# Two-layer block: gated recurrences, retention, convolutional feed-forward, RMS norms

A Trainium2 kernel in Tile, and a series of changes to it. Each change is traced through the code, then its result is given.

The kernel keeps the activations transposed, as eight `x` tiles of 128 features by 512 tokens, and runs two layers and a final RMS norm over them. Every product with `win`, `wout`, `wup` or `wdn` goes through `mm3`, which takes both operands split into a high and a low float32r part and accumulates three matmuls in one PSUM bank. These weights arrive over the sync queue into `raw`, are split by Scalar and Vector into `wh` and `wl`, and results leave PSUM through Vector or Scalar. `mixers` computes a gated linear attention with a block hierarchy, a retention branch and a linear recurrent unit, and `ffn` works through four groups of hidden tiles. Semaphores and slots come from the framework, which tracks reads and writes of each tile; PSUM is divided into five `mm` slots and three `sm` slots.

## The inputs

The reference program's inputs, by name, type and shape:

~~~text
x: float32 [1, 512, 1024]
norm1_w: float32 [2, 1024]
w_in: float32 [2, 1024, 3072]
lru_conv_w: float32 [2, 4, 512]
lru_conv_b: float32 [2, 512]
lru_wa: float32 [2, 8, 64, 64]
lru_ba: float32 [2, 512]
lru_wx: float32 [2, 8, 64, 64]
lru_bx: float32 [2, 512]
lru_lambda: float32 [2, 512]
ret_norm_w: float32 [2, 256]
hg_lower_bounds: float32 [2, 256]
hg_norm_w: float32 [2, 256]
w_out: float32 [2, 1024, 1024]
norm2_w: float32 [2, 1024]
ffn_w_up: float32 [2, 1024, 5632]
ffn_conv_w: float32 [2, 3, 5632]
ffn_conv_b: float32 [2, 5632]
ffn_w_down: float32 [2, 2816, 1024]
final_norm_w: float32 [1024]
~~~

## The kernel

This version passes the check below.

~~~python
from contextlib import ExitStack
import concourse.bass as bass
import concourse.tile as tile
from concourse import mybir
from concourse._compat import with_exitstack
F32 = mybir.dt.float32
F32R = mybir.dt.float32r
U8 = mybir.dt.uint8
AF = mybir.ActivationFunctionType
ALU = mybir.AluOpType
PSUM = bass.MemoryType.PSUM
S = 512
D = 1024
DEPTH = 2
KD = D // 128
NC = S // 128
NU = 22
GROUPS = [6, 6, 5, 5]
LEVELS = [1, 2, 4, 8, 16, 32, 64]
EPS = 1e-6
PCOLS = {}
_o = 0
for _n, _w in (
    ("n1", 8), ("n2", 8), ("lcw", 16), ("lcb", 4), ("lba", 4), ("lbx", 4), ("lam", 4),
    ("rnw", 2), ("hnw", 2), ("lb", 2), ("fcw", 132), ("fcb", 44),
):
    PCOLS[_n] = _o
    _o += _w
PL = _o
CCOLS = {}
_o = 0
for _n, _w in (
    ("ident", 128), ("tri", 128), ("kdec", 16), ("hind", 2), ("hmean", 2), ("dmean", 1), ("eps", 1),
    ("cos", S), ("sin", S), ("G0", S), ("G1", S), ("mask", 448),
):
    CCOLS[_n] = (_o, _w)
    _o += _w
CW = _o
CSMALL = CCOLS["cos"][0]
WIN = (
    [("f", 2304), ("f", 2048), ("v", 2560, 0), ("v", 2560, 1), ("f", 2432), ("f", 2176)]
    + [("f", 1024), ("f", 1280), ("v", 1536, 0), ("v", 1536, 1), ("f", 1152), ("f", 1408)]
    + [("f", 128 * j) for j in range(4)]
    + [("f", 1792), ("f", 1920), ("f", 2816), ("f", 2944)]
    + [("f", 512 + 128 * j) for j in range(4)]
)
@with_exitstack
def kernel_body(ctx, tc, x_in, win, wout, wup, wdn, lruw, params, consts, out):
    nc = tc.nc
    V, A, G, T = nc.vector, nc.scalar, nc.gpsimd, nc.tensor
    const = ctx.enter_context(tc.tile_pool(name="const", bufs=1))
    xpool = ctx.enter_context(tc.tile_pool(name="xp", bufs=1))
    xwpool = ctx.enter_context(tc.tile_pool(name="xwp", bufs=1))
    rpool = ctx.enter_context(tc.tile_pool(name="rp", bufs=1))
    rawp = ctx.enter_context(tc.tile_pool(name="raw", bufs=3))
    wp = ctx.enter_context(tc.tile_pool(name="wp", bufs=4))
    mm_ps = ctx.enter_context(tc.tile_pool(name="mm", bufs=5, space=PSUM))
    sm_ps = ctx.enter_context(tc.tile_pool(name="sm", bufs=3, space=PSUM))
    prm = const.tile([128, DEPTH * PL + 8], F32, name="prm")
    nc.scalar.dma_start(out=prm, in_=params)
    x = []
    for k in range(KD):
        t = xpool.tile([128, S], F32, name=f"x{k}")
        nc.scalar.dma_start(out=t, in_=x_in[:, k, :])
        x.append(t)
    csm = const.tile([128, CSMALL], F32, name="csm")
    nc.scalar.dma_start(out=csm, in_=consts[:, 0:CSMALL])
    msk = const.tile([128, len(LEVELS), 64], U8, name="msk")
    mskf = rpool.tile([128, len(LEVELS) * 64], F32, name="sq")
    nc.scalar.dma_start(out=mskf, in_=consts[:, CW - len(LEVELS) * 64:CW])
    V.tensor_copy(out=msk.rearrange("p i r -> p (i r)"), in_=mskf)
    cbig = const.tile([128, 4 * S], F32, name="cbig")
    nc.scalar.dma_start(out=cbig, in_=consts[:, CSMALL:CSMALL + 4 * S])
    def cc(name):
        o, w = CCOLS[name]
        return csm[:, o:o + w] if o < CSMALL else cbig[:, o - CSMALL:o - CSMALL + w]
    ident, tri, kdec = cc("ident"), cc("tri"), cc("kdec")
    hind, hmean, dmean, eps = cc("hind"), cc("hmean"), cc("dmean"), cc("eps")
    gtab = [cc("G0"), cc("G1")]
    def pc(l, name, j=0, n=1):
        o = l * PL + PCOLS[name] + j
        return prm[:, o:o + n]
    def load_w(src):
        w = src.shape[1]
        raw = rawp.tile([128, 1024], F32, name="raw")
        nc.sync.dma_start(out=raw[:, :w], in_=src)
        wh = wp.tile([128, 1024], F32R, name="wh")
        wl = wp.tile([128, 1024], F32R, name="wl")
        A.activation(out=wh[:, :w], in_=raw[:, :w], func=AF.Copy)
        V.tensor_tensor(out=wl[:, :w], in0=raw[:, :w], in1=wh[:, :w].bitcast(F32), op=ALU.subtract)
        return wh, wl
    def mm3(ps, ah, al, bh, bl, start, stop):
        T.matmul(out=ps, lhsT=ah, rhs=bh, start=start, stop=False)
        T.matmul(out=ps, lhsT=ah, rhs=bl, start=False, stop=False)
        T.matmul(out=ps, lhsT=al, rhs=bh, start=False, stop=stop)
    def rms_cols(ssq, name):
        ps = sm_ps.tile([128, NC], F32, name=f"{name}_ps", tag="sm")
        for c in range(NC):
            T.matmul(out=ps[:, c:c + 1], lhsT=ssq[:, c * 128:(c + 1) * 128], rhs=dmean)
        sd = rpool.tile([128, NC], F32, name="sd")
        A.activation(out=sd, in_=ps, func=AF.Sqrt, bias=eps)
        rc = rpool.tile([128, NC], F32, name="rc")
        V.reciprocal(out=rc, in_=sd)
        rps = sm_ps.tile([128, S], F32, name=f"{name}_rps", tag="sm")
        for c in range(NC):
            T.matmul(out=rps[:, c * 128:(c + 1) * 128], lhsT=rc[:, c:c + 1].to_broadcast([128, 128]), rhs=ident)
        rb = rpool.tile([128, S], F32, name="rb")
        A.activation(out=rb, in_=rps, func=AF.Copy)
        return rc, rb
    def norm(nw, name):
        xh, xl = [], []
        ssq = rpool.tile([128, S], F32, name="ssq")
        for k in range(KD):
            h = xwpool.tile([128, S], F32R, name=f"xh{k}")
            lo = xwpool.tile([128, S], F32R, name=f"xl{k}")
            A.activation(out=h, in_=x[k], func=AF.Copy, scale=nw(k))
            V.scalar_tensor_tensor(out=lo, in0=x[k], scalar=nw(k), in1=h.bitcast(F32),
                                   op0=ALU.mult, op1=ALU.subtract)
            xh.append(h)
            xl.append(lo)
            add_sq(ssq, k)
        rc, rb = rms_cols(ssq, name)
        return xh, xl, rc, rb
    def add_sq(ssq, k):
        if k == 0:
            A.activation(out=ssq, in_=x[0], func=AF.Square)
        else:
            sq = rpool.tile([128, S], F32, name="sq")
            A.activation(out=sq, in_=x[k], func=AF.Square)
            G.tensor_tensor(out=ssq, in0=ssq, in1=sq, op=ALU.add)
    lamc = const.tile([128, DEPTH, 4, 3], F32, name="lamc")
    lbc = const.tile([128, DEPTH, 2, 2], F32, name="lbc")
    def setup_small():
        tp = rpool
        for l in range(DEPTH):
            lam = pc(l, "lam", 0, 4)
            ab = tp.tile([128, 4], F32, name="sp_ab")
            V.tensor_scalar(out=ab, in0=lam, scalar1=-1.0, scalar2=None, op0=ALU.mult)
            rl = tp.tile([128, 4], F32, name="sp_rl")
            V.tensor_scalar(out=rl, in0=ab, scalar1=0.0, scalar2=None, op0=ALU.max)
            V.tensor_tensor(out=ab, in0=ab, in1=lam, op=ALU.max)
            e = tp.tile([128, 4], F32, name="sp_e")
            A.activation(out=e, in_=ab, func=AF.Exp, scale=-1.0)
            z = tp.tile([128, 4], F32, name="sp_z")
            V.tensor_scalar(out=z, in0=e, scalar1=2.0, scalar2=None, op0=ALU.add)
            V.reciprocal(out=z, in_=z)
            V.tensor_tensor(out=z, in0=z, in1=e, op=ALU.mult)
            z2 = tp.tile([128, 4], F32, name="sp_z2")
            V.tensor_tensor(out=z2, in0=z, in1=z, op=ALU.mult)
            s = tp.tile([128, 4], F32, name="sp_s")
            V.tensor_scalar(out=s, in0=z2, scalar1=1.0 / 17.0, scalar2=1.0 / 15.0, op0=ALU.mult, op1=ALU.add)
            for d in (13, 11, 9, 7, 5, 3, 1):
                V.tensor_tensor(out=s, in0=s, in1=z2, op=ALU.mult)
                V.tensor_scalar(out=s, in0=s, scalar1=1.0 / d, scalar2=None, op0=ALU.add)
            V.tensor_tensor(out=s, in0=s, in1=z, op=ALU.mult)
            V.scalar_tensor_tensor(out=s, in0=s, scalar=2.0, in1=rl, op0=ALU.mult, op1=ALU.add)
            for i, f in enumerate((-8.0, -16.0, 8.0)):
                V.tensor_scalar(out=lamc[:, l, :, i], in0=s, scalar1=f, scalar2=None, op0=ALU.mult)
        p0, p1 = pc(0, "lb", 0, 2), pc(1, "lb", 0, 2)
        mx = tp.tile([128, 2], F32, name="sm_m")
        V.tensor_tensor(out=mx, in0=p0, in1=p1, op=ALU.max)
        ex = tp.tile([128, 2, 2], F32, name="sm_e")
        V.tensor_tensor(out=ex[:, 0, :], in0=p0, in1=mx, op=ALU.subtract)
        V.tensor_tensor(out=ex[:, 1, :], in0=p1, in1=mx, op=ALU.subtract)
        A.activation(out=ex, in_=ex, func=AF.Exp)
        V.tensor_tensor(out=mx, in0=ex[:, 0, :], in1=ex[:, 1, :], op=ALU.add)
        V.reciprocal(out=mx, in_=mx)
        for l in range(DEPTH):
            V.tensor_tensor(out=ex[:, l, :], in0=ex[:, l, :], in1=mx, op=ALU.mult)
        V.tensor_tensor(out=ex[:, 1, :], in0=ex[:, 0, :], in1=ex[:, 1, :], op=ALU.add)
        for l in (1, 0):
            V.tensor_tensor(out=lbc[:, l, :, 0], in0=ex[:, l, :], in1=ex[:, 0, :], op=ALU.subtract)
            V.tensor_scalar(out=lbc[:, l, :, 1], in0=lbc[:, l, :, 0], scalar1=-1.0, scalar2=1.0,
                            op0=ALU.mult, op1=ALU.add)
    def mixers(l, xh, xl, rc, rb):
        ms = ExitStack()
        mp = ms.enter_context(tc.tile_pool(name=f"mix{l}", bufs=2, reuse_waits="tile"))
        wsrc = iter(range(len(WIN)))
        lw = mp.tile([128, 2, 4, 128], F32, name="lw", bufs=1)
        nc.sync.dma_start(out=lw, in_=lruw[l])
        def proj():
            wh, wl = load_w(win[l, next(wsrc)])
            ps = mm_ps.tile([128, S], F32, name="pps", tag="mm")
            for k in range(KD):
                sl = slice(k * 128, (k + 1) * 128)
                mm3(ps, wh[:, sl], wl[:, sl], xh[k], xl[k], k == 0, k == KD - 1)
            return ps
        def evac(name, **kw):
            ps = proj()
            t = mp.tile([128, S], F32, name=name, **kw)
            V.tensor_tensor(out=t, in0=ps, in1=rb, op=ALU.mult)
            return t
        def proj_v(name):
            ws = [load_w(win[l, next(wsrc)]) for _ in range(2)]
            v = mp.tile([128, NC, 256], F32, name=name, bufs=1)
            for c in range(NC):
                ps = mm_ps.tile([128, 256], F32, name="vps", tag="mm")
                ts = slice(c * 128, (c + 1) * 128)
                for k in range(KD):
                    wh, wl = ws[k // 4]
                    sl = slice((k % 4) * 256, (k % 4 + 1) * 256)
                    mm3(ps, xh[k][:, ts], xl[k][:, ts], wh[:, sl], wl[:, sl], k == 0, k == KD - 1)
                A.activation(out=v[:, c, :], in_=ps, func=AF.Copy, scale=rc[:, c:c + 1])
            return v
        def head_norm(src, name):
            sq = mp.tile([128, S], F32, name="sq", bufs=1)
            A.activation(out=sq, in_=src, func=AF.Square)
            ps = sm_ps.tile([128, NC, 2], F32, name=f"{name}_ps", tag="sm")
            for c in range(NC):
                T.matmul(out=ps[:, c, :], lhsT=sq[:, c * 128:(c + 1) * 128], rhs=hmean)
            sd = mp.tile([128, NC, 2], F32, name="hn_sd")
            A.activation(out=sd, in_=ps, func=AF.Sqrt, bias=eps)
            hc = mp.tile([128, NC, 2], F32, name="hn_rc")
            V.reciprocal(out=hc, in_=sd)
            rps = sm_ps.tile([128, S], F32, name=f"{name}_rps", tag="sm")
            for c in range(NC):
                for h in range(2):
                    T.matmul(out=rps[64 * h:64 * h + 64, c * 128:(c + 1) * 128],
                             lhsT=hc[:, c, h:h + 1].to_broadcast([128, 64]), rhs=ident, skip_group_check=True)
            return rps
        def split_y(pool, src, name):
            h = pool.tile([128, S], F32R, name=f"{name}h", bufs=1)
            lo = pool.tile([128, S], F32R, name=f"{name}l", bufs=1)
            A.activation(out=h, in_=src, func=AF.Copy)
            V.tensor_tensor(out=lo, in0=src, in1=h.bitcast(F32), op=ALU.subtract)
            return h, lo
        def gated(on, nw, name):
            g = evac("ev", bufs=3)
            A.activation(out=g, in_=g, func=AF.Silu)
            V.scalar_tensor_tensor(out=g, in0=on, scalar=nw, in1=g, op0=ALU.mult, op1=ALU.mult)
            return split_y(mp, g, name)
        hp = ExitStack()
        hpool = hp.enter_context(tc.tile_pool(name=f"hg{l}", bufs=1, reuse_waits="tile"))
        def level(kt, qp, st, i, s):
            nb = 64 // s
            pl = sm_ps.tile([128, NC, 2, 64], F32, name="hg_pl", tag="sm")
            for c in range(NC):
                rhs = qp[:, :, c * 128:(c + 1) * 128].rearrange("p h (b t s) -> p h b t s", t=2, s=s)[:, :, :, 1, :]
                T.matmul(out=pl[:, c].rearrange("p h (b s) -> p h b s", s=s),
                         lhsT=kt[:, c * 128:(c + 1) * 128], rhs=rhs)
            V.copy_predicated(
                out=st.rearrange("p g (b t s) -> p g b t s", t=2, s=s)[:, :, :, 1, :],
                mask=msk[:, i, :].rearrange("p (b s) -> p b s", s=s).unsqueeze(1).to_broadcast([128, NC * 2, nb, s]),
                data=pl.rearrange("p c h (b s) -> p (c h) b s", s=s),
            )
        def extend(kt, qp, p, s):
            nb = S // (2 * s)
            pv = p[:, 0:2 * nb].rearrange("p (b t) -> p b t", t=2)
            kl = kt.rearrange("p (b t s) -> p b t s", t=2, s=s)[:, :, 0, :]
            G.tensor_tensor(out=kl, in0=kl, in1=pv[:, :, 1:2].to_broadcast([128, nb, s]), op=ALU.mult)
            qr = qp.rearrange("p h (b t s) -> p h b t s", t=2, s=s)[:, :, :, 1, :]
            V.tensor_tensor(out=qr, in0=qr,
                            in1=pv[:, :, 0].unsqueeze(1).unsqueeze(3).to_broadcast([128, 2, nb, s]), op=ALU.mult)
            p2 = hpool.tile([128, S // 2], F32, name="hg_p", bufs=2)
            V.tensor_tensor(out=p2[:, 0:nb], in0=pv[:, :, 0], in1=pv[:, :, 1], op=ALU.mult)
            return p2
        hv = None
        hon = []
        for ft in range(2):
            fp = evac("ev", bufs=3)
            f = hpool.tile([128, S], F32, name="hg_f", bufs=2)
            kt = hpool.tile([128, S], F32, name="hg_k", bufs=2)
            lb, olb = lbc[:, l, ft, 0:1], lbc[:, l, ft, 1:2]
            A.activation(out=f, in_=fp, func=AF.Sigmoid)
            A.activation(out=kt, in_=fp, func=AF.Sigmoid, scale=-1.0)
            V.tensor_scalar(out=f, in0=f, scalar1=olb, scalar2=lb, op0=ALU.mult, op1=ALU.add)
            V.tensor_scalar(out=kt, in0=kt, scalar1=olb, scalar2=None, op0=ALU.mult)
            q = evac("ev", bufs=3)
            A.activation(out=q, in_=q, func=AF.Silu)
            qk = mp.tile([128, S], F32, name="sq", bufs=1)
            G.tensor_tensor(out=qk, in0=q, in1=kt, op=ALU.mult)
            qp = hpool.tile([128, 2, S], F32, name="hg_qp")
            G.memset(qp, 0.0)
            for h in range(2):
                hs = slice(64 * h, 64 * h + 64)
                V.tensor_tensor(out=qp[hs, h, :], in0=q[hs, :], in1=f[hs, :], op=ALU.mult)
            dps = sm_ps.tile([128, NC, 2], F32, name="hg_dps", tag="sm")
            for c in range(NC):
                T.matmul(out=dps[:, c, :], lhsT=qk[:, c * 128:(c + 1) * 128], rhs=hind)
            st = hpool.tile([128, NC * 2, 128], F32, name="hg_st")
            V.tensor_tensor(out=st, in0=dps.rearrange("p c h -> p (c h)").unsqueeze(2).to_broadcast([128, NC * 2, 128]),
                            in1=ident.unsqueeze(1).to_broadcast([128, NC * 2, 128]), op=ALU.mult)
            if hv is None:
                hv = proj_v("hg_v")
            p = f
            for i, s in enumerate(LEVELS):
                level(kt, qp, st, i, s)
                p = extend(kt, qp, p, s)
            ps = sm_ps.tile([128, 2, 2, 128], F32, name="hg_p128", tag="sm")
            for j in range(2):
                c = 2 * j
                T.matmul(out=ps[:, j], lhsT=kt[:, c * 128:(c + 1) * 128], rhs=qp[:, :, (c + 1) * 128:(c + 2) * 128])
            s128 = hpool.tile([128, 2, 2, 128], F32, name="hg_s128")
            A.activation(out=s128, in_=ps, func=AF.Copy)
            p = extend(kt, qp, p, 128)
            s256 = []
            for m in range(2):
                ps = sm_ps.tile([128, 2, 256], F32, name="hg_p256", tag="sm")
                T.matmul(out=ps, lhsT=kt[:, m * 128:(m + 1) * 128], rhs=qp[:, :, 256:512])
                t = hpool.tile([128, 2, 256], F32, name=f"hg_s256_{m}")
                A.activation(out=t, in_=ps, func=AF.Copy)
                s256.append(t)
            ops = sm_ps.tile([128, S], F32, name="hg_o", tag="sm")
            def pv(c, n0, n1, sc, start):
                for h in range(2):
                    d0 = (2 * ft + h) * 64
                    T.matmul(out=ops[64 * h:64 * h + 64, n0:n1], lhsT=hv[:, c, d0:d0 + 64], rhs=sc(h),
                             start=start, stop=False, skip_group_check=True)
            pv(0, 256, 512, lambda h: s256[0][:, h, :], True)
            pv(1, 256, 512, lambda h: s256[1][:, h, :], False)
            pv(0, 128, 256, lambda h: s128[:, 0, h, :], False)
            pv(2, 384, 512, lambda h: s128[:, 1, h, :], False)
            for c in range(NC):
                pv(c, c * 128, (c + 1) * 128, lambda h: st[:, 2 * c + h, :], False)
            o = mp.tile([128, S], F32, name="hg_on")
            A.activation(out=o, in_=ops, func=AF.Copy)
            rps = head_norm(o, "hgn")
            V.tensor_tensor(out=o, in0=o, in1=rps, op=ALU.mult)
            hon.append(o)
        hp.close()
        lp = ExitStack()
        lpool = lp.enter_context(tc.tile_pool(name=f"lr{l}", bufs=1, reuse_waits="tile"))
        def rope(name):
            a = evac("ev", bufs=3)
            sw = mp.tile([128, S], F32, name="rp_s", bufs=1)
            for b in range(4):
                src = (b ^ 1) * 32
                nc.sync.dma_start(out=sw[b * 32:(b + 1) * 32, :], in_=a[src:src + 32, :])
            r = mp.tile([128, S], F32, name=name)
            V.tensor_tensor(out=r, in0=a, in1=cc("cos"), op=ALU.mult)
            G.tensor_tensor(out=sw, in0=sw, in1=cc("sin"), op=ALU.mult)
            V.tensor_tensor(out=r, in0=r, in1=sw, op=ALU.add)
            return r
        rv = None
        ron = []
        for ft in range(2):
            rq = rope("rq")
            rk = rope("rk")
            if rv is None:
                rv = proj_v("rv")
            ops = sm_ps.tile([128, S], F32, name="rt_o", tag="sm")
            for m in range(NC):
                n = S - 128 * m
                sts = []
                for h in range(2):
                    hd = 2 * ft + h
                    hs = slice(64 * h, 64 * h + 64)
                    ps = sm_ps.tile([128, S], F32, name="rt_ps", tag="sm")
                    T.matmul(out=ps[:, :n], lhsT=rk[hs, m * 128:(m + 1) * 128], rhs=rq[hs, m * 128:S])
                    st = mp.tile([128, S], F32, name="rt_st", bufs=3)
                    kd = kdec[:, hd * NC + m:hd * NC + m + 1]
                    V.scalar_tensor_tensor(out=st[:, 0:128], in0=ps[:, 0:128], scalar=kd, in1=tri,
                                           op0=ALU.mult, op1=ALU.mult)
                    if n > 128:
                        A.activation(out=st[:, 128:n], in_=ps[:, 128:n], func=AF.Copy, scale=kd)
                    sts.append(st)
                for h in range(2):
                    d0 = (2 * ft + h) * 64
                    T.matmul(out=ops[64 * h:64 * h + 64, m * 128:S], lhsT=rv[:, m, d0:d0 + 64], rhs=sts[h][:, :n],
                             start=m == 0, stop=False, skip_group_check=True)
            o = mp.tile([128, S], F32, name="rt_on")
            V.tensor_tensor(out=o, in0=ops, in1=gtab[ft], op=ALU.mult)
            rps = head_norm(o, "rtn")
            V.tensor_tensor(out=o, in0=o, in1=rps, op=ALU.mult)
            ron.append(o)
        hl = []
        for j in range(4):
            xr = evac("ev", bufs=3)
            xc = lpool.tile([128, S], F32, name="lr_xc")
            A.activation(out=xc, in_=xr, func=AF.Identity, scale=pc(l, "lcw", 3 * 4 + j), bias=pc(l, "lcb", j))
            for d in (1, 2, 3):
                V.scalar_tensor_tensor(out=xc[:, d:], in0=xr[:, :S - d], scalar=pc(l, "lcw", (3 - d) * 4 + j),
                                       in1=xc[:, d:], op0=ALU.mult, op1=ALU.add)
            gates = []
            for w, b in ((0, "lba"), (1, "lbx")):
                ps = sm_ps.tile([128, S], F32, name="lr_ps", tag="sm")
                T.matmul(out=ps, lhsT=lw[:, w, j, :], rhs=xc)
                g = lpool.tile([128, S], F32, name=f"lr_g{w}")
                A.activation(out=g, in_=ps, func=AF.Sigmoid, bias=pc(l, b, j))
                gates.append(g)
            r, ig = gates
            G.tensor_tensor(out=ig, in0=ig, in1=xc, op=ALU.mult)
            a = lpool.tile([128, S], F32, name="lr_a")
            a2 = lpool.tile([128, S], F32, name="lr_a2")
            A.activation(out=a, in_=r, func=AF.Exp, scale=lamc[:, l, j, 0:1])
            A.activation(out=a2, in_=r, func=AF.Exp, scale=lamc[:, l, j, 1:2])
            A.activation(out=r, in_=r, func=AF.Tanh, scale=lamc[:, l, j, 2:3])
            V.scalar_tensor_tensor(out=a2, in0=a2, scalar=1.0, in1=r, op0=ALU.add, op1=ALU.mult)
            A.activation(out=a2, in_=a2, func=AF.Sqrt)
            G.tensor_tensor(out=a2, in0=a2, in1=ig, op=ALU.mult)
            h = mp.tile([128, S], F32, name="lr_h", bufs=4)
            V.tensor_tensor_scan(out=h, data0=a, data1=a2, initial=0.0, op0=ALU.mult, op1=ALU.add)
            hl.append(h)
        yr = [gated(ron[ft], pc(l, "rnw", ft), f"yr{ft}") for ft in range(2)]
        yh = [gated(hon[ft], pc(l, "hnw", ft), f"yh{ft}") for ft in range(2)]
        yl = []
        for j in range(4):
            g = evac("ev", bufs=3)
            A.activation(out=g, in_=g, func=AF.Gelu_apprx_tanh)
            V.tensor_tensor(out=g, in0=g, in1=hl[j], op=ALU.mult)
            yl.append(split_y(lpool, g, f"yl{j}"))
        y = yl + yr + yh
        order = [4, 5, 6, 7, 0, 1, 2, 3]
        for m in range(KD):
            wh, wl = load_w(wout[l, m])
            ps = mm_ps.tile([128, S], F32, name="ops", tag="mm")
            for i, k in enumerate(order):
                sl = slice(k * 128, (k + 1) * 128)
                mm3(ps, wh[:, sl], wl[:, sl], y[k][0], y[k][1], i == 0, i == KD - 1)
            V.tensor_tensor(out=x[m], in0=x[m], in1=ps, op=ALU.add)
        lp.close()
        ms.close()
    def ffn(l, xh, xl, rb):
        fs = ExitStack()
        fp = fs.enter_context(tc.tile_pool(name=f"ffn{l}", bufs=2, reuse_waits="tile"))
        starts = [sum(GROUPS[:i]) for i in range(len(GROUPS))]
        g_t = {}
        def conv_up(t, name):
            wh, wl = load_w(wup[l, t])
            ps = mm_ps.tile([128, S], F32, name="ups", tag="mm")
            for k in range(KD):
                sl = slice(k * 128, (k + 1) * 128)
                mm3(ps, wh[:, sl], wl[:, sl], xh[k], xl[k], k == 0, k == KD - 1)
            hs = fp.tile([128, S], F32, name="hs")
            V.tensor_tensor(out=hs, in0=ps, in1=rb, op=ALU.mult)
            cv = fp.tile([128, S], F32, name=name)
            A.activation(out=cv, in_=hs, func=AF.Identity, scale=pc(l, "fcw", 88 + t), bias=pc(l, "fcb", t))
            for d in (1, 2):
                V.scalar_tensor_tensor(out=cv[:, d:], in0=hs[:, :S - d], scalar=pc(l, "fcw", (2 - d) * 44 + t),
                                       in1=cv[:, d:], op0=ALU.mult, op1=ALU.add)
            return cv
        def up(gi):
            for t in range(starts[gi], starts[gi] + GROUPS[gi]):
                ga = conv_up(t, "cg")
                A.activation(out=ga, in_=ga, func=AF.Silu)
                va = conv_up(t + NU, "cvv")
                V.tensor_tensor(out=va, in0=ga, in1=va, op=ALU.mult)
                h = fp.tile([128, S], F32R, name="gh", bufs=12)
                lo = fp.tile([128, S], F32R, name="gl", bufs=12)
                A.activation(out=h, in_=va, func=AF.Copy)
                V.tensor_tensor(out=lo, in0=va, in1=h.bitcast(F32), op=ALU.subtract)
                g_t[t] = (h, lo)
        def down(gi):
            n = GROUPS[gi]
            base = starts[gi] * 1024
            for m in range(KD):
                wh, wl = load_w(wdn[l, :, base + m * n * 128:base + (m + 1) * n * 128])
                ps = mm_ps.tile([128, S], F32, name="dps", tag="mm")
                for i in range(n):
                    h, lo = g_t[starts[gi] + i]
                    sl = slice(i * 128, (i + 1) * 128)
                    mm3(ps, wh[:, sl], wl[:, sl], h, lo, i == 0, i == n - 1)
                V.tensor_tensor(out=x[m], in0=x[m], in1=ps, op=ALU.add)
        up(0)
        up(1)
        down(0)
        up(2)
        down(1)
        up(3)
        down(2)
        down(3)
        fs.close()
    for l in range(DEPTH):
        xh, xl, rc, rb = norm(lambda k: pc(l, "n1", k), f"n1_{l}")
        if l == 0:
            setup_small()
        mixers(l, xh, xl, rc, rb)
        xh, xl, rc, rb = norm(lambda k: pc(l, "n2", k), f"n2_{l}")
        ffn(l, xh, xl, rb)
    ssq = rpool.tile([128, S], F32, name="ssq")
    for k in range(KD):
        add_sq(ssq, k)
    rc, rb = rms_cols(ssq, "nf")
    for k in range(KD):
        o = DEPTH * PL + k
        V.scalar_tensor_tensor(out=x[k], in0=x[k], scalar=prm[:, o:o + 1], in1=rb, op0=ALU.mult, op1=ALU.mult)
        nc.sync.dma_start(out=out[:, k, :], in_=x[k])
def _layout(inputs):
    import numpy as np
    a = {k: np.asarray(v) for k, v in inputs.items()}
    def cols(v):
        return v.reshape(-1, 128).T
    def tiles(w):
        k, c = w.shape[0] // 128, w.shape[1] // 128
        return w.reshape(k, 128, c, 128).transpose(2, 1, 0, 3).reshape(c, 128, k * 128)
    x = a["x"][0].T.reshape(KD, 128, S).transpose(1, 0, 2)
    win = []
    for l in range(DEPTH):
        w = a["w_in"][l]
        ts = []
        for e in WIN:
            if e[0] == "f":
                ts.append(tiles(w[:, e[1]:e[1] + 128])[0])
            else:
                h = w[512 * e[2]:512 * e[2] + 512, e[1]:e[1] + 256]
                ts.append(h.reshape(4, 128, 256).transpose(1, 0, 2).reshape(128, 1024))
        win.append(np.stack(ts))
    win = np.stack(win)
    wout = np.stack([tiles(a["w_out"][l]) for l in range(DEPTH)])
    wup = np.stack([tiles(a["ffn_w_up"][l]) for l in range(DEPTH)])
    wdn = []
    for l in range(DEPTH):
        r, parts = 0, []
        for n in GROUPS:
            parts += list(tiles(a["ffn_w_down"][l][r:r + n * 128]))
            r += n * 128
        wdn.append(np.concatenate(parts, axis=1))
    wdn = np.stack(wdn)
    lruw = np.zeros((DEPTH, 128, 2, 4, 128), a["lru_wa"].dtype)
    for i, nm in enumerate(("lru_wa", "lru_wx")):
        for b in range(8):
            o = 64 * (b % 2)
            lruw[:, o:o + 64, i, b // 2, o:o + 64] = a[nm][:, b]
    ps = []
    for l in range(DEPTH):
        ps += [
            cols(a["norm1_w"][l]), cols(a["norm2_w"][l]), cols(a["lru_conv_w"][l].reshape(-1)),
            cols(a["lru_conv_b"][l]), cols(a["lru_ba"][l]), cols(a["lru_bx"][l]), cols(a["lru_lambda"][l]),
            cols(a["ret_norm_w"][l]), cols(a["hg_norm_w"][l]), cols(a["hg_lower_bounds"][l]),
            cols(a["ffn_conv_w"][l].reshape(-1)), cols(a["ffn_conv_b"][l]),
        ]
    ps.append(cols(a["final_norm_w"]))
    params = np.concatenate(ps, axis=1)
    return [x, win, wout, wup, wdn, lruw, params] + _constants()
def _constants():
    import numpy as np
    f = np.float32
    c = np.zeros((128, CW), f)
    def put(name, v):
        o, w = CCOLS[name]
        c[:, o:o + w] = v
    i = np.arange(128)
    put("ident", np.eye(128))
    put("tri", (i[:, None] <= i[None, :]))
    lg = np.log1p(-np.exp2(-5.0 - np.arange(4)))
    kd = np.concatenate([np.exp(-lg[h] * (np.arange(NC)[None, :] * 128 + i[:, None])) * 0.125 for h in range(4)], axis=1)
    put("kdec", kd)
    hi = (i[:, None] // 64 == np.arange(2)[None, :])
    put("hind", hi)
    put("hmean", hi / 64.0)
    put("dmean", 1.0 / D)
    put("eps", EPS)
    inv = f(10000.0) ** (-np.arange(0, 64, 2, dtype=f) / f(64))
    ang = (np.arange(S, dtype=f)[:, None] * inv[None, :]).astype(f).astype(np.float64)
    put("cos", np.cos(ang).T[i % 32])
    put("sin", np.sin(ang).T[i % 32] * np.where(i % 64 < 32, -1.0, 1.0)[:, None])
    for ft in range(2):
        put(f"G{ft}", np.exp(lg[2 * ft + i // 64][:, None] * np.arange(S)[None, :]))
    m = np.zeros((128, len(LEVELS), 64), f)
    r = np.arange(64)
    for j, s in enumerate(LEVELS):
        b = (r // s) * 2 * s
        m[:, j, :] = (i[:, None] >= b[None, :]) & (i[:, None] < b[None, :] + s)
    put("mask", m.reshape(128, -1))
    return [c]
_NAMES = ["x", "win", "wout", "wup", "wdn", "lruw", "params", "consts"]
def kernel(**inputs):
    import numpy as np
    import concourse.bacc as bacc
    from concourse.bass_utils import run_bass_kernel_spmd
    nc = bacc.Bacc("TRN2", target_bir_lowering=False, num_devices=1)
    arrays, args = {}, []
    for name, v in zip(_NAMES, _layout(inputs)):
        v = np.ascontiguousarray(v)
        arrays[f"in_{name}_dram"] = v
        args.append(nc.dram_tensor(f"in_{name}_dram", v.shape, mybir.dt.from_np(v.dtype), kind="ExternalInput").ap())
    args.append(nc.dram_tensor("out_0_dram", (128, KD, S), F32, kind="ExternalOutput").ap())
    with tile.TileContext(nc) as tc:
        kernel_body(tc, *args)
    r = run_bass_kernel_spmd(nc, [arrays], core_ids=[0])
    o = r.results[0]["out_0_dram"]
    return np.ascontiguousarray(o.transpose(1, 0, 2).reshape(D, S).T).reshape(1, S, D)
~~~

## The check

Each version is built for the chip and then run in the instruction-level simulator with its race detector on. The run must end, and the outputs must be finite and agree with the reference within bounds. A version can fail by a data race (a PSUM bank conflict among them), a semaphore race, a deadlock, NaN or inf, wrong values, a read of memory that it has not written, or a refusal by the build. The simulator fills memory that was never written with NaN and refuses most reads of bytes that still belong to an earlier tile. Tile gives a tile its slot at its first write; tiles of one tag take their slots in the order in which the code first writes them, while other ready work may be reordered; a deadlock over slots is found when the kernel is built.

## Change 1, to the kernel above

~~~diff
--- before.py
+++ after.py
@@ -93,14 +93,22 @@
         T.matmul(out=ps, lhsT=ah, rhs=bh, start=start, stop=False)
         T.matmul(out=ps, lhsT=ah, rhs=bl, start=False, stop=False)
         T.matmul(out=ps, lhsT=al, rhs=bh, start=False, stop=stop)
+    def rsqrt_cols(pool, ps, shape, name):
+        sd = pool.tile(shape, F32, name=f"{name}_sd")
+        A.activation(out=sd, in_=ps, func=AF.Sqrt, bias=eps)
+        rc = pool.tile(shape, F32, name=f"{name}_rc")
+        V.reciprocal(out=rc, in_=sd)
+        t = pool.tile(shape, F32, name=f"{name}_nt")
+        V.tensor_tensor(out=t, in0=rc, in1=rc, op=ALU.mult)
+        V.scalar_tensor_tensor(out=t, in0=ps, scalar=EPS, in1=t, op0=ALU.add, op1=ALU.mult)
+        V.tensor_scalar(out=t, in0=t, scalar1=-0.5, scalar2=1.5, op0=ALU.mult, op1=ALU.add)
+        V.tensor_tensor(out=rc, in0=rc, in1=t, op=ALU.mult)
+        return rc
     def rms_cols(ssq, name):
         ps = sm_ps.tile([128, NC], F32, name=f"{name}_ps", tag="sm")
         for c in range(NC):
             T.matmul(out=ps[:, c:c + 1], lhsT=ssq[:, c * 128:(c + 1) * 128], rhs=dmean)
-        sd = rpool.tile([128, NC], F32, name="sd")
-        A.activation(out=sd, in_=ps, func=AF.Sqrt, bias=eps)
-        rc = rpool.tile([128, NC], F32, name="rc")
-        V.reciprocal(out=rc, in_=sd)
+        rc = rsqrt_cols(rpool, ps, [128, NC], "rms")
         rps = sm_ps.tile([128, S], F32, name=f"{name}_rps", tag="sm")
         for c in range(NC):
             T.matmul(out=rps[:, c * 128:(c + 1) * 128], lhsT=rc[:, c:c + 1].to_broadcast([128, 128]), rhs=ident)
~~~

The change adds rsqrt_cols, which follows Sqrt and reciprocal with a Newton correction, and makes rms_cols take rc from it. Two things are to be checked: whether the correction uses the same mean plus EPS that Sqrt took and converges to its reciprocal square root, and whether ps and the one-slot rpool tiles rms_sd, rms_rc and rms_nt stay valid until their last readers finish.

`A.activation(out=sd, in_=ps, func=AF.Sqrt, bias=eps)` takes the root of ps plus the eps column, which `put("eps", EPS)` fills with 1e-6. The Vector line adds `scalar=EPS` to the same ps and multiplies by rc squared, so t is (ps + EPS)·rc². The next line gives 1.5 − 0.5·t, and the last multiplies rc by it. A relative error e in rc becomes about −1.5e², so the step converges to 1/sqrt(ps + EPS). Only one input of that Vector line, ps, lies in PSUM.

ps holds one of three `sm` slots. Its readers are the Sqrt and the `scalar_tensor_tensor`; both precede the first write of rps and neither needs rps, so no slot wait closes a ring. rms_sd, rms_rc and rms_nt have one slot each. The longest-lived reader of rc is `scale=rc[:, c:c + 1]` in `proj_v`, which is traced before the next `rms_cols` writes that slot. The tracked write of rc by the closing `V.tensor_tensor` precedes the broadcast matmuls that read it.

Verdict: it passes the check.

Result: the version passed the check.

## Change 2, to the kernel above

~~~diff
--- before.py
+++ after.py
@@ -308,10 +308,10 @@
                              start=start, stop=False, skip_group_check=True)
             pv(0, 256, 512, lambda h: s256[0][:, h, :], True)
             pv(1, 256, 512, lambda h: s256[1][:, h, :], False)
-            pv(0, 128, 256, lambda h: s128[:, 0, h, :], False)
+            pv(0, 128, 256, lambda h: s128[:, 0, h, :], True)
             pv(2, 384, 512, lambda h: s128[:, 1, h, :], False)
             for c in range(NC):
-                pv(c, c * 128, (c + 1) * 128, lambda h: st[:, 2 * c + h, :], False)
+                pv(c, c * 128, (c + 1) * 128, lambda h: st[:, 2 * c + h, :], c == 0)
             o = mp.tile([128, S], F32, name="hg_on")
             A.activation(out=o, in_=ops, func=AF.Copy)
             rps = head_norm(o, "hgn")
~~~

The change passes start=True to two more sets of pv matmuls into ops: the 128:256 block from s128, and the c == 0 block. Two things are to be checked: whether the written bits of ops columns 256:512 still make later pv calls add after pv(0, 128, 256) starts, and whether columns 128:512 still accumulate after the c == 0 start.

`ops` is [128, 512] in fp32, 2,048 bytes per partition, exactly one PSUM bank. Each `pv` call issues two matmuls, for partitions 0:64 and 64:128. The page "PSUM — Partial Sum Buffer" of the Trainium skill states that a starting matmul clears the written bits of the whole bank in the quadrants it writes, not only those of its columns, and leaves the data. The two calls on 256:512 set those bits and sum s256[0] and s256[1]. `pv(0, 128, 256, ..., True)` then clears them and sets only 128:256. So `pv(2, 384, 512, ...)` finds clear bits and overwrites 384:512, losing both s256 terms there.

In the loop, c == 0 starts again on 0:128 and clears every other column. Block c = 1 then overwrites 128:256 and loses s128[:, 0]. Block c = 2 overwrites the s256 sums in 256:384, and c = 3 overwrites s128[:, 1] in 384:512. Every token from 128 on keeps only its own diagonal block, so `A.activation(out=o, in_=ops, func=AF.Copy)` copies finite but wrong sums.

Verdict: it gives wrong values.

Result: the version gave wrong values.

~~~text
output 0 (1, 512, 1024): relative error 6.633e-02 (under 2e-2 is asked for); farthest at (0, 129, 1010): -7.441693305969238 for 6.482747554779053
~~~

## Change 3, on top of change 1

~~~diff
--- before.py
+++ after.py
@@ -216,10 +216,7 @@
             ps = sm_ps.tile([128, NC, 2], F32, name=f"{name}_ps", tag="sm")
             for c in range(NC):
                 T.matmul(out=ps[:, c, :], lhsT=sq[:, c * 128:(c + 1) * 128], rhs=hmean)
-            sd = mp.tile([128, NC, 2], F32, name="hn_sd")
-            A.activation(out=sd, in_=ps, func=AF.Sqrt, bias=eps)
-            hc = mp.tile([128, NC, 2], F32, name="hn_rc")
-            V.reciprocal(out=hc, in_=sd)
+            hc = rsqrt_cols(mp, ps, [128, NC, 2], "hn")
             rps = sm_ps.tile([128, S], F32, name=f"{name}_rps", tag="sm")
             for c in range(NC):
                 for h in range(2):
~~~

The change replaces the Sqrt and reciprocal in head_norm by a call to rsqrt_cols on mp, giving hc a Newton correction. Two things are to be checked: whether ps keeps its sm slot through the later Vector read while ops and rps draw on the same three slots, and whether the correction on the [128, NC, 2] tiles is complete in hc before the broadcast matmuls read it.

`ops` is last read by `A.activation(out=o, in_=ops, func=AF.Copy)` in the first branch and by `V.tensor_tensor(out=o, in0=ops, in1=gtab[ft], op=ALU.mult)` in the retention branch. Both lines stand before `head_norm(o, ...)`, so ops gives back its slot without needing ps. ps is read by the Sqrt and by the `scalar_tensor_tensor`, which needs only ps and t. rps is first written after hc exists, hence after both reads of ps, so the later read of ps waits on nothing that waits for ps.

sd, rc and t are [128, 4, 2], the shape of ps, at 32 bytes per partition. mp gives hn_sd, hn_rc and hn_nt two slots each; `mixers` makes four calls, and a third call reuses slots whose readers were traced two calls earlier. ps is the mean over 64 features, since hmean is `hi / 64.0`, and t uses the same ps plus EPS as the Sqrt. `V.tensor_tensor(out=rc, in0=rc, in1=t, op=ALU.mult)` writes all eight columns of rc before `return rc`, and the matmuls on `hc[:, c, h:h + 1]` carry a tracked dependency on that write.

Verdict: it passes the check.

Result: the version passed the check.

## Change 4, to the kernel above

~~~diff
--- before.py
+++ after.py
@@ -31,7 +31,7 @@
 _o = 0
 for _n, _w in (
     ("ident", 128), ("tri", 128), ("kdec", 16), ("hind", 2), ("hmean", 2), ("dmean", 1), ("eps", 1),
-    ("cos", S), ("sin", S), ("G0", S), ("G1", S), ("mask", 448),
+    ("cos", S), ("sin", S), ("G0", S), ("G1", S),
 ):
     CCOLS[_n] = (_o, _w)
     _o += _w
@@ -45,7 +45,7 @@
     + [("f", 512 + 128 * j) for j in range(4)]
 )
 @with_exitstack
-def kernel_body(ctx, tc, x_in, win, wout, wup, wdn, lruw, params, consts, out):
+def kernel_body(ctx, tc, x_in, win, wout, wup, wdn, lruw, params, consts, cmask, out):
     nc = tc.nc
     V, A, G, T = nc.vector, nc.scalar, nc.gpsimd, nc.tensor
     const = ctx.enter_context(tc.tile_pool(name="const", bufs=1))
@@ -66,11 +66,9 @@
     csm = const.tile([128, CSMALL], F32, name="csm")
     nc.scalar.dma_start(out=csm, in_=consts[:, 0:CSMALL])
     msk = const.tile([128, len(LEVELS), 64], U8, name="msk")
-    mskf = rpool.tile([128, len(LEVELS) * 64], F32, name="sq")
-    nc.scalar.dma_start(out=mskf, in_=consts[:, CW - len(LEVELS) * 64:CW])
-    V.tensor_copy(out=msk.rearrange("p i r -> p (i r)"), in_=mskf)
-    cbig = const.tile([128, 4 * S], F32, name="cbig")
-    nc.scalar.dma_start(out=cbig, in_=consts[:, CSMALL:CSMALL + 4 * S])
+    nc.scalar.dma_start(out=msk, in_=cmask)
+    cbig = const.tile([128, CW - CSMALL], F32, name="cbig")
+    nc.scalar.dma_start(out=cbig, in_=consts[:, CSMALL:CW])
     def cc(name):
         o, w = CCOLS[name]
         return csm[:, o:o + w] if o < CSMALL else cbig[:, o - CSMALL:o - CSMALL + w]
@@ -308,10 +306,10 @@
                              start=start, stop=False, skip_group_check=True)
             pv(0, 256, 512, lambda h: s256[0][:, h, :], True)
             pv(1, 256, 512, lambda h: s256[1][:, h, :], False)
-            pv(0, 128, 256, lambda h: s128[:, 0, h, :], False)
+            pv(0, 128, 256, lambda h: s128[:, 0, h, :], True)
             pv(2, 384, 512, lambda h: s128[:, 1, h, :], False)
             for c in range(NC):
-                pv(c, c * 128, (c + 1) * 128, lambda h: st[:, 2 * c + h, :], False)
+                pv(c, c * 128, (c + 1) * 128, lambda h: st[:, 2 * c + h, :], c == 0)
             o = mp.tile([128, S], F32, name="hg_on")
             A.activation(out=o, in_=ops, func=AF.Copy)
             rps = head_norm(o, "hgn")
@@ -551,9 +549,8 @@
     for j, s in enumerate(LEVELS):
         b = (r // s) * 2 * s
         m[:, j, :] = (i[:, None] >= b[None, :]) & (i[:, None] < b[None, :] + s)
-    put("mask", m.reshape(128, -1))
-    return [c]
-_NAMES = ["x", "win", "wout", "wup", "wdn", "lruw", "params", "consts"]
+    return [c, m]
+_NAMES = ["x", "win", "wout", "wup", "wdn", "lruw", "params", "consts", "cmask"]
 def kernel(**inputs):
     import numpy as np
     import concourse.bacc as bacc
~~~

The change moves the mask from consts to a new input cmask, loaded by DMA straight into msk, and passes start=True to two more sets of pv matmuls. Two things are to be checked: whether the dtype _constants gives m suits a scalar-queue DMA into the U8 tile msk, and whether ops keeps the written bits of earlier columns across the added starts.

`m = np.zeros((128, len(LEVELS), 64), f)` has the type f, which is `np.float32`, and `return [c, m]` passes it on as cmask. `kernel` declares each input with `mybir.dt.from_np(v.dtype)`, so cmask is a float32 DRAM tensor of [128, 7, 64]. msk has the same shape but is declared U8. `nc.scalar.dma_start(out=msk, in_=cmask)` must therefore turn four-byte floats into bytes on the way. The page "DMA: Bandwidth & Descriptors" of the Trainium skill states that a cast during DMA belongs to GpSimd alone and that this is enforced at build time. The scalar queue is a hardware-generated queue, so this line is refused as it is traced.

The added starts hold a second fault. ops fills one 2,048-byte bank, and `pv(0, 128, 256, ..., True)` clears the written bits that 256:512 had received; the c == 0 start clears those of 128:512. Later blocks would overwrite their partial sums. That fault needs a run to show, while the DMA line near the top of `kernel_body` stops the build first.

Verdict: the build refuses it.

Result: the version was refused by the build.

~~~text
ValueError: only gpsimd can initiate dmas that cast (dtypes that differ, or float32r to float32r), but attempted to cast in_=AP(tensor=DRamTensorHandle(name='in_cmask_dram', shape=VecI64([128, 7, 64]), dtype=dt.float32, base_partition=0, manual_sbuf_range=None, manual_base_name=None, donated_from=None), offset=0, ap=[[448, 128], [64, 7], [1, 64]], const_val=None, runtime_checks=(), dep_tracking_offset=None) to out=AP(tensor=Tile(name='msk_99', shape=VecI64([128, 7, 64]), dtype=dt.uint8, base_partition=0, manual_sbuf_range=None, manual_base_name=None, donated_from=None), offset=0, ap=[[448, 128], [64, 7], [1, 64]], const_val=None, runtime_checks=(), dep_tracking_offset=None)
  line 566, in kernel: kernel_body(tc, *args)
  line 69, in kernel_body: nc.scalar.dma_start(out=msk, in_=cmask)
~~~

## Change 5, to the kernel above

~~~diff
--- before.py
+++ after.py
@@ -45,7 +45,7 @@
     + [("f", 512 + 128 * j) for j in range(4)]
 )
 @with_exitstack
-def kernel_body(ctx, tc, x_in, win, wout, wup, wdn, lruw, params, consts, out):
+def kernel_body(ctx, tc, x_in, win, wout, wup, wdn, lruw, params, consts, cmask, out):
     nc = tc.nc
     V, A, G, T = nc.vector, nc.scalar, nc.gpsimd, nc.tensor
     const = ctx.enter_context(tc.tile_pool(name="const", bufs=1))
@@ -66,11 +66,9 @@
     csm = const.tile([128, CSMALL], F32, name="csm")
     nc.scalar.dma_start(out=csm, in_=consts[:, 0:CSMALL])
     msk = const.tile([128, len(LEVELS), 64], U8, name="msk")
-    mskf = rpool.tile([128, len(LEVELS) * 64], F32, name="sq")
-    nc.scalar.dma_start(out=mskf, in_=consts[:, CW - len(LEVELS) * 64:CW])
-    V.tensor_copy(out=msk.rearrange("p i r -> p (i r)"), in_=mskf)
-    cbig = const.tile([128, 4 * S], F32, name="cbig")
-    nc.scalar.dma_start(out=cbig, in_=consts[:, CSMALL:CSMALL + 4 * S])
+    nc.scalar.dma_start(out=msk, in_=cmask)
+    cbig = const.tile([128, CW - CSMALL], F32, name="cbig")
+    nc.scalar.dma_start(out=cbig, in_=consts[:, CSMALL:CW])
     def cc(name):
         o, w = CCOLS[name]
         return csm[:, o:o + w] if o < CSMALL else cbig[:, o - CSMALL:o - CSMALL + w]
@@ -546,14 +544,13 @@
     put("sin", np.sin(ang).T[i % 32] * np.where(i % 64 < 32, -1.0, 1.0)[:, None])
     for ft in range(2):
         put(f"G{ft}", np.exp(lg[2 * ft + i // 64][:, None] * np.arange(S)[None, :]))
-    m = np.zeros((128, len(LEVELS), 64), f)
+    m = np.zeros((128, len(LEVELS), 64), np.uint8)
     r = np.arange(64)
     for j, s in enumerate(LEVELS):
         b = (r // s) * 2 * s
         m[:, j, :] = (i[:, None] >= b[None, :]) & (i[:, None] < b[None, :] + s)
-    put("mask", m.reshape(128, -1))
-    return [c]
-_NAMES = ["x", "win", "wout", "wup", "wdn", "lruw", "params", "consts"]
+    return [c, m]
+_NAMES = ["x", "win", "wout", "wup", "wdn", "lruw", "params", "consts", "cmask"]
 def kernel(**inputs):
     import numpy as np
     import concourse.bacc as bacc
~~~

The change builds the mask as a uint8 input cmask, loads it by DMA straight into msk, and widens cbig to CW - CSMALL columns. Two things are to be checked: whether cmask agrees with msk in dtype, shape and argument position so that the DMA is a plain copy, and whether the wider cbig fits in SBUF with cc's offsets still right.

`m = np.zeros((128, len(LEVELS), 64), np.uint8)` receives the comparison results as 0 and 1, and `mybir.dt.from_np(v.dtype)` declares cmask as uint8 [128, 7, 64]. msk is U8 with the same shape, so `nc.scalar.dma_start(out=msk, in_=cmask)` moves 448 bytes per partition with no cast. `_layout` returns seven arrays plus `[c, m]`, `_NAMES` has nine names, and with the output appended they match `x_in` to `out` in order. The reads of msk in `V.copy_predicated` depend on that tracked write.

CCOLS still lists mask, so CW − CSMALL is 2,048 + 448 = 2,496 columns, the width of both sides of the cbig load. `cc` subtracts CSMALL, giving 0, 512, 1,024 and 1,536 for cos, sin, G0 and G1. The extra 448 columns cost 1,792 bytes. With the mix and lr pools open, the declared tiles come to about 208,800 bytes per partition, and now about 210,600. The page "SBUF — State Buffer" of the Trainium skill gives about 208 KiB usable, 212,992 bytes.

Verdict: it passes the check.

Result: the version passed the check.

## Change 6, on top of change 5

~~~diff
--- before.py
+++ after.py
@@ -31,7 +31,7 @@
 _o = 0
 for _n, _w in (
     ("ident", 128), ("tri", 128), ("kdec", 16), ("hind", 2), ("hmean", 2), ("dmean", 1), ("eps", 1),
-    ("cos", S), ("sin", S), ("G0", S), ("G1", S), ("mask", 448),
+    ("cos", S), ("sin", S), ("G0", S), ("G1", S),
 ):
     CCOLS[_n] = (_o, _w)
     _o += _w
@@ -66,9 +66,11 @@
     csm = const.tile([128, CSMALL], F32, name="csm")
     nc.scalar.dma_start(out=csm, in_=consts[:, 0:CSMALL])
     msk = const.tile([128, len(LEVELS), 64], U8, name="msk")
-    nc.scalar.dma_start(out=msk, in_=cmask)
-    cbig = const.tile([128, CW - CSMALL], F32, name="cbig")
-    nc.scalar.dma_start(out=cbig, in_=consts[:, CSMALL:CW])
+    mskf = rpool.tile([128, len(LEVELS) * 64], F32, name="sq")
+    nc.scalar.dma_start(out=mskf, in_=consts[:, CW - len(LEVELS) * 64:CW])
+    V.tensor_copy(out=msk.rearrange("p i r -> p (i r)"), in_=mskf)
+    cbig = const.tile([128, 4 * S], F32, name="cbig")
+    nc.scalar.dma_start(out=cbig, in_=consts[:, CSMALL:CSMALL + 4 * S])
     def cc(name):
         o, w = CCOLS[name]
         return csm[:, o:o + w] if o < CSMALL else cbig[:, o - CSMALL:o - CSMALL + w]
@@ -306,10 +308,10 @@
                              start=start, stop=False, skip_group_check=True)
             pv(0, 256, 512, lambda h: s256[0][:, h, :], True)
             pv(1, 256, 512, lambda h: s256[1][:, h, :], False)
-            pv(0, 128, 256, lambda h: s128[:, 0, h, :], False)
+            pv(0, 128, 256, lambda h: s128[:, 0, h, :], True)
             pv(2, 384, 512, lambda h: s128[:, 1, h, :], False)
             for c in range(NC):
-                pv(c, c * 128, (c + 1) * 128, lambda h: st[:, 2 * c + h, :], False)
+                pv(c, c * 128, (c + 1) * 128, lambda h: st[:, 2 * c + h, :], c == 0)
             o = mp.tile([128, S], F32, name="hg_on")
             A.activation(out=o, in_=ops, func=AF.Copy)
             rps = head_norm(o, "hgn")
~~~

The change drops the mask entry from CCOLS, fills msk again from consts through mskf with cmask still passed, and sets start=True on two more sets of pv matmuls. Two things are to be checked: whether the last 448 columns of consts below CW hold the mask that msk needs, and whether ops keeps the written bits of earlier columns across the added starts.

CSMALL is 278, and without the mask entry CCOLS ends with G1, so CW is 278 + 2,048 = 2,326. `put("G1", ...)` fills columns 1,814 to 2,325. The slice `consts[:, CW - len(LEVELS) * 64:CW]` is 1,878 to 2,325, which is G1 at tokens 64 to 511. In the version it starts from the mask goes only into m, returned as cmask, so mskf receives decay factors. For `i` = 6, s = 64, msk needs 1 on partitions 0:64. It receives G1 at tokens 448 to 511, at most about 0.03 on partitions 0:64 and 0.17 on the rest, which become 0 in U8. `V.copy_predicated` then copies nothing, and in each chunk queries 64:128 lose keys 0:64.

The added starts are a second fault, reached later because `level` fills st before `pv` runs. ops is one bank; `pv(0, 128, 256, ..., True)` clears the written bits of 256:512 and the c == 0 start clears those of 128:512, so later blocks overwrite their partial sums. Both leave finite, wrong outputs.

Verdict: it gives wrong values.

Result: the version gave wrong values.

~~~text
output 0 (1, 512, 1024): relative error 1.063e+00 (under 2e-2 is asked for); farthest at (0, 183, 572): 25.969972610473633 for -15.699726104736328
~~~
